# A change to a kernel

A Trainium2 kernel in raw Bass. Each change is traced through the code before it is run; then its result is given, and at the end why.

## The inputs

From the reference program:

~~~python
D_MODEL = 1024
BATCH = 1
SEQ = 256
DEPTH = 2
DEC_BATCH = 8
DEC_SEQ = 8
PAST_LEN = 2048
PAGE_SIZE = 128
PLE_DIM = 256
W_POOL = 512
POOL_WINDOWS = (2, 4, 8, 16)
N_POOL_GROUPS = 4
POOL_GROUP = W_POOL // N_POOL_GROUPS
POOL_BUF = max(POOL_WINDOWS) - 1
W_SCONV = 512
SCONV_K = 3
W_CCONV = 512
CCONV_K = 31
D_FF = 2816
N_BRANCH = 3
IN_COLS = W_POOL + 3 * W_SCONV + 2 * W_CCONV + N_BRANCH * D_MODEL
EPS = 1e-6
kernel_name = "hybrid_pool_shortconv_conformer_decoder_step"
~~~

The reference program's inputs, by name, type and shape:

~~~text
x_prompt: float32 [1, 256, 1024]
x_sample: float32 [8, 8, 1024]
p_prompt: float32 [2, 1, 256, 256]
p_sample: float32 [2, 8, 8, 256]
state_pool: float32 [2, 8, 15, 512]
state_sconv: float32 [2, 8, 2, 512]
state_cconv: float32 [2, 8, 30, 512]
g_f1_pre: float32 [2, 1024]
w_f1_gate: float32 [2, 1024, 2816]
w_f1_up: float32 [2, 1024, 2816]
w_f1_down: float32 [2, 2816, 1024]
g_f1_post: float32 [2, 1024]
g_mix_pre: float32 [2, 1024]
w_in: float32 [2, 1024, 6144]
pool_w: float32 [2, 4, 128, 128]
pool_scale: float32 [2, 512]
w_pool_out: float32 [2, 512, 1024]
sc_conv: float32 [2, 3, 512]
w_sc_out: float32 [2, 512, 1024]
cf_conv: float32 [2, 31, 512]
cf_conv_b: float32 [2, 512]
cf_ln_g: float32 [2, 512]
cf_ln_b: float32 [2, 512]
w_cf_out: float32 [2, 512, 1024]
w_o: float32 [2, 1024, 1024]
g_mix_post: float32 [2, 1024]
g_f2_pre: float32 [2, 1024]
w_f2_gate: float32 [2, 1024, 2816]
w_f2_up: float32 [2, 1024, 2816]
w_f2_down: float32 [2, 2816, 1024]
g_f2_post: float32 [2, 1024]
g_ple_pre: float32 [2, 1024]
w_ple_gate: float32 [2, 1024, 1024]
w_ple_proj: float32 [2, 256, 1024]
g_ple_post: float32 [2, 1024]
g_final: float32 [1024]
~~~

## The kernel

This version passes the check below. Parts that the changes do not touch are left out, as marked.

~~~python
from contextlib import ExitStack
import concourse.bass as bass
from concourse import mybir
F32 = mybir.dt.float32
F32R = mybir.dt.float32r
ALU = mybir.AluOpType
ACT = mybir.ActivationFunctionType
P = 128
DEPTH = 2
D = 1024
DFF = 2816
W = 512
# ... lines 13 to 16 left out
DT, FT, WT, PT = D // P, DFF // P, W // P, PLE // P
EPS = 1e-6
CK, SK, WMAX = 31, 3, 16
CH, SH, AH = CK - 1, SK - 1, WMAX - 1
def padded(h):
    return h + SEQ + NSEQ * (h + SLEN)
PHASES = [("f1_up", FT // 2, DT), ("f1_dn", DT // 2, FT // 2),
# ... lines 24 to 28 left out
PAIRS = {n: p for n, p, _ in PHASES}
HALF = {n: t * P for n, _, t in PHASES}
PAIR0 = {n: sum(p for _, p, _ in PHASES[:i]) for i, (n, _, _) in enumerate(PHASES)}
NPAIR = sum(PAIRS.values())
NHALF = 4 * NPAIR
HMAX = max(HALF.values())
_MOVED = [("f1_up", 4 * PAIRS["f1_up"]), ("glu", 8), ("short", 8), ("pool", 4), ("bgate", 4),
# ... lines 36 to 58 left out
_COLS = [("g_f1_post", DT), ("g_mix_pre", DT), ("g_mix_post", DT), ("g_f2_pre", DT), ("g_f2_post", DT),
# ... lines 60 to 62 left out
NCOL = sum(k for _, k in _COLS)
FIRST_G = DEPTH * NCOL
COUNTS = FIRST_G + DT
NPAR = COUNTS + WT * AH
# ... lines 67 to 70 left out
def trunk(nc, x, par, side, early, w_proj, g_rows, streams, y, states):
    with ExitStack() as ctx:
        def sb(name, cols, dt=F32, where=ctx):
            return where.enter_context(nc.sbuf_tensor(name, [P, *cols], dt))
        def sem(name):
            return ctx.enter_context(nc.semaphore(name))
        raw = sb("raw", [4, HMAX])
        w_hi_sb = sb("w_hi_sb", [4, HMAX], F32R)
        w_lo_sb = sb("w_lo_sb", [4, HMAX], F32R)
# ... lines 80 to 89 left out
        pars = sb("pars", [NPAR])
# ... lines 91 to 102 left out
        pw_lo = sb("pw_lo", [WT * P], F32R)
        with ExitStack() as ffn:
            mid_hi = sb("mid_hi", [FT, T], F32R, ffn)
            mid_lo = sb("mid_lo", [FT, T], F32R, ffn)
        cbuf = sb("cbuf", [WT, padded(CH)])
        sbuf = sb("sbuf", [WT, padded(SH)])
        abuf = sb("abuf", [WT, padded(AH)])
        bg = sb("bg", [WT, T])
        cc = sb("cc", [WT, T])
        y0_hi = sb("y0_hi", [WT, T], F32R)
        y0_lo = sb("y0_lo", [WT, T], F32R)
        y1_hi = sb("y1_hi", [WT, T], F32R)
        y1_lo = sb("y1_lo", [WT, T], F32R)
        win = sb("win", [2, padded(AH)])
        pmf = sb("pmf", [T])
        gate = sb("gate", [DT, T])
        ps = ctx.enter_context(nc.psum_tensor("ps", [P, 8, 512], F32))
        STATB = 7
        bc = ps[:, STATB, 64:64 + T]
        FIRST_BANKS = (4, 5, 6, 3)
        EARLY = 3
        EARLY_W = EARLY * PT * P
        PROJ = (DT - EARLY) * PT * P
        early_hi = y0_hi[:, :, :].rearrange("p k t -> p (k t)")[:, 0:EARLY_W]
# ... lines 127 to 132 stand in the diff
        PROJ_DVE = 3
        PROJ_ACT = DT - EARLY - PROJ_DVE
        POOLW_OUT = (ps[:, 5, 0:T], ps[:, 6, 0:T], bc, ps[:, 0, 0:T])
        LONG_SUM = (ps[:, 4, 0:T], ps[:, 5, 0:T], ps[:, 4, 0:T])
        SHORT_SUM = ps[:, 6, 0:T]
        gain_in = sem("gain_in")
        x_in = [sem(f"x_in{c}") for c in range(DT // 2)]
        pars_in = sem("pars_in")
        first_raw_in = {n: sem(f"first_raw_in{n}") for n in ("0a", "1a", "2a", "3a", "0b", "2b")}
        first_hi = sem("first_hi")
        first_lo = sem("first_lo")
        raw_in = [sem("raw_in0"), sem("raw_in1")]
        early_in = sem("early_in")
        side_in = sem("side_in")
        const_ready = sem("const_ready")
        w_hi = sem("w_hi")
        w_lo = sem("w_lo")
        halves_done = sem("halves_done")
        moved = sem("moved")
        squared = sem("squared")
        f_out = sem("f_out")
        summed = sem("summed")
        stat_full = sem("stat_full")
        root_ready = sem("root_ready")
        rinv_ready = sem("rinv_ready")
        bc_full = sem("bc_full")
        rb_ready = sem("rb_ready")
        par_ready = sem("par_ready")
        step_t = sem("step_t")
        h_ready = sem("h_ready")
        xhi_ready = sem("xhi_ready")
        x0_hi = sem("x0_hi")
        early_proj_in = sem("early_proj_in")
        early_proj_hi = sem("early_proj_hi")
        early_proj_split = sem("early_proj_split")
        early_dve = sem("early_dve")
# ... lines 169 to 224 left out
        y_act = sem("y_act")
        tick = sem("tick")
        SPREAD = ("post1", "post2", "post3", "pre3", "post4")
        WIDE = (None, "pre1", "ln", "pre2")
        PIECE = [slice(0, HALF["f1_up"] // 2), slice(HALF["f1_up"] // 2, HALF["f1_up"])]
        block = ctx.enter_context(nc.Block())
        def v_half(L, ph, pair, j):
            return L * NHALF + 4 * (PAIR0[ph] + pair) + j + 1
        def v_moved(L, ph, n):
            return L * NMOVED + MOVED0[ph] + n + 5
        def v_sq(L, name, m):
            return L * NSQ + (m + 1 if name is None else DT + SQ0[name] + m + 1)
        def v_f(L, n, m):
            return (L * 3 + n) * DT + m + 3
        def v_stat(L, name):
            return L * NSTAT + (1 if name is None else STAT[name] + 2)
        def v_bc(L, name):
            return L * len(SPREAD) + SPREAD.index(name) + 1
        def v_x(L, b, m):
            return DT + L * NX + X0[b] + m + 1
        def v_xhi(L, b, m):
            return DT + L * NXH + XH0[b] + m + (1 if b == "m" else 0)
        def x_over_proj(L, m):
# ... lines 248 to 253 stand in the diff
            return t[:, SEQ:T].rearrange("p (s t) -> p s t", t=SLEN)
        def pad_prompt(t, hist_rows, at):
            return t[:, at:at + SEQ]
        def pad_sample(t, hist_rows, at, n=SLEN):
            return t[:, hist_rows + SEQ:].rearrange("p (s w) -> p s w", w=hist_rows + SLEN)[:, :, at:at + n]
        def part(i, buf, hist_rows, tile, at):
            row = buf[:, tile, :]
            return pad_sample(row, hist_rows, at) if i else pad_prompt(row, hist_rows, at)
        def tok(i, row):
            return sample(row) if i else prompt(row)
        STEP = [ga[:, 0, :], ga[:, 1, :], gb[:, 0, :], gb[:, 1, :]]
        CHASE_SQ = [bg[:, i, :] for i in range(WT)] + [cc[:, i, :] for i in range(WT)]
        cbuf_flat = cbuf[:, :, :].rearrange("p k w -> p (k w)")
        abuf_flat = abuf[:, :, :].rearrange("p k w -> p (k w)")
        HT = [cbuf_flat[:, i * CW:(i + 1) * CW] for i in range(4)] + [abuf_flat[:, 0:CW]]
        HT_ORDER, HT_BANK = (0, 1, 4, 2, 3), {0: 1, 1: 2, 4: 4, 2: 5, 3: 6}
        QT_BANK = (4, 5, 0, 1, 6)
        G_ROW = [hist[:, (2 if c is None else c) * CW:(3 if c is None else c + 1) * CW] for _, c in CHUNKS]
        HG = [bg[:, :, :].rearrange("p k t -> p (k t)")[:, 0:CW], cc[:, :, :].rearrange("p k t -> p (k t)")[:, 0:CW]]
        SQ_OUT = win[:, :, :].rearrange("p k w -> p (k w)")[:, 0:CW]
        SQ_OUT_DVE = cc[:, :, :].rearrange("p k t -> p (k t)")[:, CW:2 * CW]
        LAST = DEPTH - 1
        acc, fold = pmf[:, 0:len(CHUNKS)], meanw
        sbuf_flat = sbuf[:, :, :].rearrange("p k w -> p (k w)")
        H_TAIL, Q_TAIL = [sbuf_flat[:, n * CW:(n + 1) * CW].rearrange("p (m a t) -> p m a t", m=4, a=2) for n in range(2)]
        LAST_SQ = bg[:, :, :].rearrange("p k t -> p (k t)")[:, CW:CW + TPAD]
        def tokens_of(t, tail, m, chunk):
            b, c = CHUNKS[chunk]
            if c is None:
                return tail[:, m, :, :].rearrange("p a t -> p (a t)")
            return t[:, 4 * c + m, b * P:(b + 1) * P]
        POOL_X = (0, 2, 4, 6)
        win_flat = win[:, :, :].rearrange("p k w -> p (k w)")
        SCALED_H = {0: pmf[:, :], 2: pmf[:, :], 4: win_flat[:, 0:T], 6: win_flat[:, T:2 * T]}
        def v_pool_x(L, n, m):
            return (L * 4 + n) * len(POOL_X) + POOL_X.index(m) + 1
        TAILED = ("post1", "post2", "post4")
        @block.sync
        def _(sp):
            def load_x(c):
                k = slice(2 * c, 2 * c + 2)
                sp.dma_start(h[:, k, :], x.rearrange("p (k t) -> p k t", t=T)[:, k, :]).then_inc(x_in[c], 16)
            def load_first(half, cols, signal):
# ... lines 297 to 313 stand in the diff
            load_x(2)
            load_first(0, PIECE[1], first_raw_in["0b"])
            load_x(3)
# ... lines 317 to 322 stand in the diff
                sp.wait_ge(stored, L * 16 + 16)
                sp.sem_inc(tick, 1)
                sp.wait_ge(pw_split, L * 2 + 2)
                sp.dma_start(hist[:, 0:PT * T + WT * P], early[bass.ds(L, 1), :, :].rearrange("a p n -> (a p) n")).then_inc(early_in, 16)
                for ph, n, _ in PHASES:
                    if ph == "f1_dn":
                        sp.wait_ge(pw_split, L * 2 + 4)
                        sp.dma_start(hist[:, 0:sum(HISTORY)],
                                     side[bass.ds(L, 1), :, :].rearrange("a p n -> (a p) n")).then_inc(side_in, 16)
                    if ph == "wo":
                        sp.wait_ge(moved, v_moved(L, "out1", DT - 1))
                        sp.dma_start(early_raw, w_proj[bass.ds(L, 1), :, 0:EARLY_W].rearrange("a p n -> (a p) n")).then_inc(early_proj_in, 16)
# ... lines 335 to 342 stand in the diff
                            load_pair(L, ph, i)
                if L + 1 < DEPTH:
                    load_pair(L + 1, "f1_up", 0)
            sp.wait_ge(stored, 16 * (DEPTH + 1))
            sp.dma_start(hist[:, 0:3 * CW], g_rows).then_inc(rows_in, 16)
            for n, i in enumerate((2, 3, 4)):
                sp.wait_ge(y_dve, n + 1)
                sp.dma_start(y[:, i * CW:(i + 1) * CW], HT[i]).then_inc(stored, 16)
            sp.wait_ge(stored, 16 * (DEPTH + 1 + len(CHUNKS)))
        @block.tensor
        def _(pe):
            WARM_SIG, WARM_ROOT, WARM_X = 6, 3, 9
            WARM_FIRST, WARM_SECOND = 12, 2
            def products(out, w, n, rhs_hi, rhs_lo, start, stop):
                whi, wlo = w_hi_sb[:, w, n:n + P], w_lo_sb[:, w, n:n + P]
                pe.matmul(out, whi, rhs_hi, start=start, stop=False, skip_group_check=True)
                pe.matmul(out, whi, rhs_lo, start=False, stop=False, skip_group_check=True)
                return pe.matmul(out, wlo, rhs_hi, start=False, stop=stop, skip_group_check=True)
            def wait_half(L, ph, pair, j):
                pe.wait_ge(w_lo, v_half(L, ph, pair, j) + 4)
            def pair_of_x(L, ph, pair, moved0, between={}, stat=None, banks_free=False, xl=None, inside={}):
                for j in range(4):
                    wait_half(L, ph, pair, j)
                    if j < 3 and banks_free:
# ... lines 367 to 369 left out
                    for k in range(DT):
                        if xl is not None and j == 0:
# ... lines 372 to 378 left out
            def first_pair(L, ph, xl, new_hi):
# ... lines 380 to 385 left out
                def with_hi(j, k):
                    w = slice(k * P, (k + 1) * P)
                    out = ps[:, FIRST_BANKS[j], 0:T]
                    pe.matmul(out, w_hi_sb[:, j, w], x_hi[:, k, :], start=k == 0, stop=False, skip_group_check=True)
                    pe.matmul(out, w_lo_sb[:, j, w], x_hi[:, k, :], start=False, stop=False, skip_group_check=True)
                def with_lo(j, k):
                    return pe.matmul(ps[:, FIRST_BANKS[j], 0:T], w_hi_sb[:, j, k * P:(k + 1) * P], x_lo[:, k, :],
# ... lines 393 to 421 left out
            def turn_h(i):
                if CHUNKS[i][1] is None:
# ... lines 424 to 473 left out
            def down(L, ph, banks_left, which, n):
                with pe.Fori(0, PAIRS[ph]) as i:
# ... lines 476 to 496 left out
            def very_first_pair():
                def with_hi(j, ks):
                    for k in ks:
                        if j == 0:
                            pe.wait_ge(x_ready, k + 1)
                        whi = w_hi_sb[:, j, k * P:(k + 1) * P]
# ... lines 503 to 505 left out
                def with_lo(j, ks):
                    for k in ks:
                        mm = pe.matmul(ps[:, FIRST_BANKS[j], 0:T], w_lo_sb[:, j, k * P:(k + 1) * P], x_hi[:, k, :],
# ... lines 509 to 519 left out
                for j in range(4):
                    ks = range(DT // 2, DT)
                    pe.wait_ge(w_hi, j + 1)
                    with_hi(j, ks)
                    wait_half(0, "f1_up", 0, j)
# ... lines 525 to 549 left out
            def last_sums():
# ... lines 551 to 553 left out
                for i, (b, c) in enumerate(CHUNKS):
# ... lines 555 to 558 left out
                    mm = pe.matmul(ps[:, STATB, b:b + 1], (fold if c is None else ident)[:, :], acc[:, i:i + 1],
# ... lines 560 to 564 left out
            for L in range(DEPTH):
                if L == 0:
                    very_first_pair()
                else:
                    first_pair(L, "f1_up", L * NX, (3, L - 1, "b4"))
                pair_of_x(L, "f1_up", 1, v_moved(L, "f1_up", 4), banks_free=True,
                          inside={(0, 5): wide_sums} if L else {(0, 2): wide_sums})
                with pe.Fori(2, PAIRS["f1_up"]) as i:
                    pair_of_x(L, "f1_up", i, v_moved(L, "f1_up", 4 * i))
                down(L, "f1_dn", v_moved(L, "f1_up", 4 * PAIRS["f1_up"] - 3), 0, 0)
# ... lines 575 to 641 left out
                pair_of_x(L, "f2_up", 1, v_moved(L, "f2_up", 4), stat="pre2", banks_free=True, inside={(0, 5): wide_sums})
                with pe.Fori(2, PAIRS["f2_up"]) as i:
                    pair_of_x(L, "f2_up", i, v_moved(L, "f2_up", 4 * i))
                down(L, "f2_dn", v_moved(L, "f2_up", 4 * PAIRS["f2_up"] - 3), 1, 2)
                pe.wait_ge(proj_split, L + 1)
                for q in (EARLY, EARLY + 1):
                    project(L, q)
                sums(L, "post3")
                project(L, EARLY + 2)
                spread(L, "post3")
                for q in range(EARLY + 3, DT):
                    project(L, q)
                pe.wait_ge(proj_dve, L * PROJ_DVE + PROJ_DVE)
                first_pair(L, "pg", v_x(L, "b3", -1), (2, L, "b3"))
                pair_of_x(L, "pg", 1, v_moved(L, "pg", 4), stat="pre3", banks_free=True, inside={(0, 1): spread, (2, 0): turn_rest_of_h} if L == LAST else {(0, 1): spread})
                if L < LAST:
                    keep_warm(WARM_SIG)
                    sums(L, "post4")
                    keep_warm(WARM_ROOT)
                    spread(L, "post4")
                    keep_warm(WARM_X, T // 2)
            last_post4()
            last_sums()
        @block.scalar
        def _(act):
            def split(L, ph, pair, j):
                if j % 2 == 0:
# ... lines 669 to 675 stand in the diff
            def finish_root(L, name):
                act.wait_ge(stat_full, v_stat(L, name))
                twice = 4.0 if name in ("post1", "post3") else 1.0
                width = W if name == "ln" else D
                e = eps[:, 1:2] if twice == 4.0 else eps[:, 0:1]
                act.activation(root[:, :], ps[:, STATB, 0:3], ACT.Sqrt, bias=e, scale=twice / width).then_inc(root_ready, 1)
            def wide_root(L, name):
                act.wait_ge(stat_full, v_stat(L, name))
                e, scale = (eps[:, 1:2], 4.0 / D) if name == "post3" else (eps[:, 0:1], 1.0 / (W if name == "ln" else D))
                act.activation((pmf if name == "ln" else rb)[:, :], bc, ACT.Sqrt, bias=e, scale=scale).then_inc(root_ready, 1)
            def keep_rb(L, name):
                act.wait_ge(bc_full, v_bc(L, name))
                act.activation(rb[:, :], bc, ACT.Copy).then_inc(rb_ready, 1)
            def output(src, L, name, m, par, gain):
                square(src, L, name, m, par)
                act.activation(f[:, bass.ds(m, 1), :] if not isinstance(m, int) else f[:, m, :], src, ACT.Copy,
                               scale=cur[:, bass.ds(COL[gain] + m, 1)] if not isinstance(m, int)
                               else cur[:, COL[gain] + m:COL[gain] + m + 1]).then_inc(f_out, 1)
            def last_output(src, L, name, m, par, gain, nxt):
                square(src, L, name, m, par)
                act.activation(f[:, m, :], src, ACT.Copy, scale=cur[:, COL[gain] + m:COL[gain] + m + 1]).then_inc(f_out, 1)
                finish_root(L, name)
                split(*nxt, 3)
            def keep_product(L, q):
                act.wait_ge(proj_done, L * DT + q + 1)
                act.activation(gate[:, q, :], ps[:, PROJ_BANKS[q], 0:T], ACT.Copy).then_inc(early_act if q < EARLY else proj_act, 1)
            def scaled(L, n, m, gain):
                if m == 2:
                    act.wait_ge(x_lo_pool, v_pool_x(L, n, 0))
                act.activation(SCALED_H[m], h[:, m, :], ACT.Copy,
                               scale=cur[:, COL[gain] + m:COL[gain] + m + 1]).then_inc(gh_ready, 1)
            def chase(L, n, pre, gain):
                act.wait_ge(h_ready, L * 4 * DT + n * DT + 1)
                scaled(L, n, 0, gain)
                if n == 1:
                    keep_product(L, 1)
                if n == 2:
                    keep_product(L, DT - 2)
                for m in range(1, DT + 1):
                    if m < DT:
                        act.wait_ge(h_ready, L * 4 * DT + n * DT + m + 1)
                        if n == 2:
                            act.wait_ge(proj_done, x_over_proj(L, m))
                        act.activation(x_hi[:, m, :], h[:, m, :], ACT.Copy,
                                       scale=cur[:, COL[gain] + m:COL[gain] + m + 1]).then_inc(xhi_ready, 1)
                        if m in POOL_X:
                            scaled(L, n, m, gain)
                        if m == 1 and n in (1, 2):
                            keep_product(L, 2 if n == 1 else DT - 1)
                    else:
                        act.wait_ge(h_ready, L * 4 * DT + n * DT + m)
                    act.activation(CHASE_SQ[m - 1], h[:, m - 1, :], ACT.Square).then_inc(squared, 1)
            def keep_turned(n):
                i = HT_ORDER[n]
                act.wait_ge(turned, n + 1)
                act.activation(HT[i], ps[:, HT_BANK[i], :], ACT.Copy).then_inc(h_kept, 1)
            def gain(L, q):
                c = COL["g_ple_post"] + q
# ... lines 734 to 740 stand in the diff
                    keep_turned(1)
                (wide_root if pre in WIDE else finish_root)(L, pre)
                act.preload_act_table(ACT.Sigmoid)
                if pre not in WIDE:
                    keep_rb(L, pre)
                for j in range(n, 3 if ph == "pg" else 4):
                    split(L, ph, 1, j)
            def sigmoid(out, src, L, ph, n):
                act.wait_ge(moved, v_moved(L, ph, n))
                act.activation(out, src, ACT.Sigmoid).then_inc(sig, 1)
            def up_step(L, ph, nxt, pair, prev_pair, split_from=0):
                for j in range(4):
                    if j >= split_from:
                        split(L, nxt, pair, j)
                    if j % 2 == 1:
                        sigmoid(sg[:, j // 2, :], ga[:, j // 2, :], L, ph, 4 * prev_pair + j - 1)
            def down_step(L, ph, nxt, pair, prev_pair, name, gain, last=False):
                for j in range(4):
                    if j >= 2:
                        act.wait_ge(halves_done, v_half(L, ph, prev_pair, j) + 4)
                        if j == 3 and last:
                            last_output(ps[:, 1, 0:T], L, name, DT - 1, 1, gain, (L, nxt, pair))
                            break
                        output(ps[:, j % 2, 0:T], L, name, 2 * prev_pair + j % 2, j % 2, gain)
                    split(L, nxt, pair, j)
            def ffn(L, up, dn, after, name, gain):
                up_step(L, up, up, 1, 0, split_from=4)
                if up == "f1_up":
                    act.wait_ge(early_in, L * 16 + 16)
                    act.activation(p_hi[:, :], p_raw, ACT.Copy).then_inc(pw_hi_ready, 1)
                    act.activation(pw_hi[:, :], pw_raw, ACT.Copy).then_inc(pw_hi_ready, 1)
                with act.Fori(2, PAIRS[up]) as i:
                    up_step(L, up, up, i, i - 1)
                up_step(L, up, dn, 0, PAIRS[up] - 1)
                if up == "f2_up":
                    act.wait_ge(proj_in, L * 16 + 16)
                    act.wait_ge(halves_done, v_half(L, up, PAIRS[up] - 1, 3) + 4)
                    act.activation(proj_hi, proj_raw, ACT.Copy).then_inc(proj_hi_ready, 1)
                act.preload_act_table(ACT.Sqrt)
                with act.Fori(1, PAIRS[dn]) as i:
# ... lines 781 to 783 left out
            def product3(L):
                k = next(tap_of_3, None)
                if k is None:
                    return
                if k == 1:
                    act.wait_ge(hist_in, L * 6 + 2)
                    act.wait_ge(glu_ready, L * WT + WT)
                if k > RING3:
                    act.wait_ge(tap3, L * (CK - 1) + k - RING3)
                c = COL["cf_conv"] + k * WT + 3
                for i in range(2):
                    op = act.activation(tok(i, sg[:, k % RING3, :]), part(i, cbuf, CH, 3, k), ACT.Copy, scale=cur[:, c:c + 1])
                op.then_inc(prod3, 1)
            def gates(L, ph, group, name, m0, nxt, pair):
                for j in range(4):
                    split(L, nxt, pair, j)
                    sigmoid(gate[:, m0 + j, :], ga[:, j % 2, :], L, group, j)
                    product3(L)
            def first_x(m):
                act.activation(x_hi[:, m, :], h[:, m, :], ACT.Copy,
                               scale=pars[:, FIRST_G + m:FIRST_G + m + 1]).then_inc(xhi_ready, 1)
            def first_split(j, cols, come, signal):
                act.wait_ge(come, 16)
                act.activation(w_hi_sb[:, j, cols], raw[:, j, cols], ACT.Copy).then_inc(signal, 1)
            def first_square(m):
# ... lines 809 to 814 stand in the diff
                come = [[first_raw_in[f"{j}a"] for j in range(4)], [first_raw_in["0b"], raw_in[0], first_raw_in["2b"], raw_in[1]]][p]
                return [(j, PIECE[p], come[j], (first_hi, w_hi)[p]) for j in range(4)]
            for p in (0, 1):
                pieces = first_pieces(p)
                for c in (2 * p, 2 * p + 1):
                    act.wait_ge(x_in[c], 16)
                    first_x(2 * c)
                    first_x(2 * c + 1)
                    if c == 2 * p:
                        first_split(*pieces[0])
                for j in (1, 2, 3):
                    first_split(*pieces[j])
# ... lines 827 to 832 stand in the diff
                keep_norm(L, None, "f1_up")
                act.wait_ge(par_ready, L + 1)
                ffn(L, "f1_up", "f1_dn", "glu", "post1", "g_f1_post")
                chase(L, 0, "pre1", "g_mix_pre")
                keep_norm(L, "pre1", "glu")
                for pair in range(2):
                    nxt = [("glu", 1), ("short", 0)][pair]
                    for j in range(4):
                        if pair:
                            split(L, nxt[0], nxt[1], j)
                        if j % 2 == 1:
                            act.wait_ge(moved, v_moved(L, "glu", 4 * pair + j))
                            act.activation(sg[:, j // 2, :], gb[:, j // 2, :], ACT.Sigmoid).then_inc(sig, 1)
                for nxt in (("short", 1), ("pool", 0), ("bgate", 0), ("gate0", 0)):
                    for j in range(4):
                        split(L, *nxt, j)
                        product3(L)
                gates(L, "gate0", "gate0", "gate0", 0, "gate0", 1)
                for j in range(4):
                    split(L, "out0", 0, j)
                    sigmoid(gate[:, 4 + j, :], ga[:, j % 2, :], L, "gate0", 4 + j)
                    product3(L)
                for j in range(4):
                    split(L, "gate1", 0, j)
                    product3(L)
                for j in range(4):
                    split(L, "gate1", 1, j)
                    sigmoid(gate[:, j, :], ga[:, j % 2, :], L, "gate1", j)
                    product3(L)
                for j in range(4):
                    split(L, "out1", 0, j)
                    sigmoid(gate[:, 4 + j, :], ga[:, j % 2, :], L, *(("gate1", 4 + j) if j < 2 else ("gate1b", j - 2)))
                    if j == 1:
                        for g in range(WT):
                            act.wait_ge(poolw_done, L * WT + g + 1)
                            act.activation(y0_hi[:, g, :], POOLW_OUT[g], ACT.Copy,
# ... lines 869 to 871 left out
                for j in range(4):
# ... lines 873 to 877 left out
                    sigmoid(gate[:, j, :], ga[:, j % 2, :], L, "gate2", j)
# ... lines 879 to 887 left out
                for j in range(4):
                    split(L, "out2", 0, j)
                    sigmoid(gate[:, 4 + j, :], ga[:, j % 2, :], L, "gate2", 4 + j)
                    if j < 2:
                        for t in (j, j + 2):
                            act.wait_ge((silu_even, silu_odd)[j], L * 2 + t // 2 + 1)
                            act.activation(y1_hi[:, t, :], cc[:, t, :], ACT.Copy).then_inc(yc_hi, 1)
                for j in range(4):
                    if j < 3:
                        split(L, "wo", 0, j)
                    for m in (2 * j, 2 * j + 1):
                        act.wait_ge(added, L * 2 * DT + DT + m + 1)
                        act.activation(x_hi[:, m, :], f[:, m, :], ACT.Copy).then_inc(xhi_ready, 1)
                act.preload_act_table(ACT.Sqrt)
                split(L, "wo", 0, 3)
                for pair, nxt in ((0, ("wo", 1)), (1, ("f2_up", 0))):
                    for j in range(4):
                        if (pair, j) == (0, 1):
                            act.wait_ge(early_proj_in, L * 16 + 16)
                            act.activation(early_hi, early_raw, ACT.Copy).then_inc(early_proj_hi, 1)
# ... lines 908 to 920 left out
                for m in range(DT):
# ... lines 922 to 924 left out
                    for q in ((m - 1,) if m < 4 else (m - 1, m) if m == 4 else (m,) if m < DT - 1 else ()):
                        if q >= 0:
                            act.wait_ge(ple_out, L * DT + q + 1)
                            square(gate[:, q, :], L, "post4", q, q % 2)
# ... lines 929 to 937 left out
                    act.wait_ge(ple_out, L * DT + DT)
                    gain(L, DT - 1)
                finish_root(L, "post4")
                if nxt_layer:
                    split(*nxt_layer, 3)
                if nxt_layer:
                    chase(L, 3, "pre4", "g_next")
            for i in range(len(CHUNKS) - 1):
                act.wait_ge(h_new, i + 1)
                if i:
                    act.wait_ge(chunk_sq, i)
                act.activation(SQ_OUT, HT[i], ACT.Square, accum_out=acc[:, i:i + 1]).then_inc(chunk_sq, 1)
            finish_root(DEPTH, None)
            act.wait_ge(rinv_ready, v_stat(DEPTH, None))
            for i in range(2):
                act.wait_ge(hg_ready, i + 1)
                b = CHUNKS[i][0]
                act.activation(HG[i], HG[i], ACT.Copy, scale=rinv[:, b:b + 1]).then_inc(y_act, 1)
            for i in range(2):
                act.wait_ge(y_act, i + 1)
                act.dma_start(y[:, i * CW:(i + 1) * CW], HG[i]).then_inc(stored, 16)
            act.wait_ge(stored, 16 * (DEPTH + 1 + len(CHUNKS)))
        @block.vector
        def _(dve):
# ... lines 962 to 968 stand in the diff
                first = isinstance(m, int) and m == 0
                src = sq[:, par, :] if src is None else src
                ends = name in TAILED and isinstance(m, int) and m == DT - 2
                if first:
                    dve.tensor_copy(ssq[:, 0:T], src).then_inc(summed, 1)
                else:
                    dve.wait_ge(summed, v_sq(L, name, m - 1))
                    dve.tensor_tensor(ssq[:, 0:T], ssq[:, 0:T], src, ALU.add).then_inc(summed, 2 if ends else 1)
            def invert(L, name):
                dve.wait_ge(root_ready, v_stat(L, name))
                dve.reciprocal(rinv[:, :], root[:, :]).then_inc(rinv_ready, 1)
            def invert_all(L, name):
                dve.wait_ge(root_ready, v_stat(L, name))
                row = (pmf if name == "ln" else rb)[:, :]
                dve.reciprocal(row, row).then_inc(rinv_ready, 1)
            def keep_product(L, q):
                dve.wait_ge(proj_done, L * DT + q + 1)
                dve.tensor_copy(gate[:, q, :], ps[:, PROJ_BANKS[q], 0:T]).then_inc(early_dve if q < EARLY else proj_dve, 1)
            def ple_h(i):
                c = COL["g_ple_post"] + i
                dve.scalar_tensor_tensor(h[:, i, :], STEP[i % len(STEP)], cur[:, c:c + 1], h[:, i, :], ALU.mult, ALU.add).then_inc(h_ready, 1)
            def boundary(L, n, b, post, pre, gain, nxt):
                g = COL[gain]
                before = L * 4 * DT + n * DT
                def step(i):
# ... lines 994 to 997 left out
                    dve.tensor_tensor(STEP[i % len(STEP)], (f if n < 3 else gate)[:, i, :], bc, ALU.mult).then_inc(step_t, 1)
# ... lines 999 to 1042 left out
                if n == 2:
                    for m in range(5, DT):
                        dve.wait_ge(squared, v_sq(L, pre, m))
                        if m > 5:
                            dve.wait_ge(summed, v_sq(L, pre, m - 2))
                        dve.tensor_tensor(ssq[:, 0:T], CHASE_SQ[4] if m == 5 else ssq[:, 0:T], CHASE_SQ[m], ALU.add
                                          ).then_inc(summed, 5 if m == 5 else 1)
                    dve.wait_ge(summed, v_sq(L, pre, DT - 2))
# ... lines 1051 to 1053 left out
                else:
                    for m in range(DT):
                        if m == DT // 2:
                            split(nxt[0], nxt[1], 1, 0)
                        add_square(L, pre, m, None, CHASE_SQ[m])
            def keep_norm(L, n, pre, ph):
                if pre in WIDE:
                    split(L, ph, 1, 1)
                    split(L, ph, 1, 2)
                    invert_all(L, pre)
                    dve.wait_ge(rinv_ready, v_stat(L, pre))
                else:
                    invert(L, pre)
# ... lines 1067 to 1085 left out
            def ffn(L, up, dn, after, which, name):
                up_step(L, up, which, up, 1, 0, FIRST_BANKS, split_from=3)
                if up == "f1_up":
# ... lines 1089 to 1091 left out
                with dve.Fori(2, PAIRS[up]) as i:
# ... lines 1093 to 1098 left out
                with dve.Fori(2, PAIRS[dn]) as i:
# ... lines 1100 to 1112 left out
            def long_taps(L, n):
                for _ in range(n):
# ... lines 1115 to 1119 left out
                    for i in range(2):
                        src = part(i, cbuf, CH, t, k)
                        before = tok(i, row if t == 3 else LONG_SUM[t])
                        dst = tok(i, row) if k == CK - 1 else before
                        if k == 0:
# ... lines 1125 to 1127 left out
                            dve.tensor_scalar(dst, src, cur[:, c:c + 1], cur[:, b:b + 1], ALU.mult, ALU.add).then_inc(tap, 1)
                        else:
                            dve.wait_ge(tap, L * NTAP + 2 * TAP_AT[k - 1, t] + i + 1)
                            dve.scalar_tensor_tensor(dst, src, cur[:, c:c + 1], before, ALU.mult, ALU.add).then_inc(tap, 1)
            NC3 = (2 * SK + 1) * WT
            def short_conv(L, t):
                dve.wait_ge(cv_ready, L * WT + t + 1)
                for k in range(SK):
                    c = COL["sc_conv"] + k * WT + t
                    for i in range(2):
                        src, before = part(i, sbuf, SH, t, k), tok(i, SHORT_SUM)
                        dst = tok(i, f[:, t, :]) if k == SK - 1 else before
                        if k == 0:
                            if t:
                                dve.wait_ge(c3, L * NC3 + 2 * SK * (t - 1) + 2 * (SK - 1) + i + 1)
                            dve.tensor_scalar(dst, src, cur[:, c:c + 1], None, ALU.mult).then_inc(c3, 1)
                        else:
                            dve.wait_ge(c3, L * NC3 + 2 * SK * t + 2 * (k - 1) + i + 1)
                            dve.scalar_tensor_tensor(dst, src, cur[:, c:c + 1], before, ALU.mult, ALU.add).then_inc(c3, 1)
            def short_gate(L, t):
                dve.wait_ge(c3, L * NC3 + 2 * SK * (t + 1))
                dve.wait_ge(moved, v_moved(L, "bgate", t))
                dve.tensor_tensor(f[:, t, :], f[:, t, :], bg[:, t, :], ALU.mult).then_inc(c3, 1)
            dve.memset(ssq[:, T:TPAD], 0.0).then_inc(w_lo, 4)
            dve.memset(ones[:, :], 1.0).then_inc(moved, 4)
            dve.memset(meanw[:, :], 1.0 / W).then_inc(const_ready, 1)
            dve.memset(eps[:, 0:1], EPS).then_inc(const_ready, 1)
            dve.memset(eps[:, 1:2], 4 * EPS).then_inc(const_ready, 1)
            def first_split(j, cols, ready, value, signal):
                dve.wait_ge(ready, value)
                dve.tensor_tensor(w_lo_sb[:, j, cols], raw[:, j, cols], w_hi_sb[:, j, cols].bitcast(F32),
                                  ALU.subtract).then_inc(signal, 1)
            for p in (0, 1):
                for c in (2 * p, 2 * p + 1):
                    for m in (2 * c, 2 * c + 1):
                        dve.wait_ge(xhi_ready, m + 1)
                        dve.scalar_tensor_tensor(x_lo[:, m, :], h[:, m, :], pars[:, FIRST_G + m:FIRST_G + m + 1],
                                                 x_hi[:, m, :].bitcast(F32), ALU.mult, ALU.subtract).then_inc(x_ready, 1)
                    if c == 2 * p:
                        first_split(0, PIECE[p], (first_hi, w_hi)[p], 1, (first_lo, w_lo)[p])
                for j in (1, 2, 3):
# ... lines 1169 to 1174 stand in the diff
                nxt_layer = (L + 1, "f1_up", 0) if L + 1 < DEPTH else None
# ... lines 1176 to 1183 stand in the diff
                keep_norm(L, 1, "pre1", "glu")
                for n, (ph, pair, nxt) in enumerate([("glu", 0, ("glu", 1)), ("glu", 1, ("short", 0)),
                                                     ("short", 0, ("short", 1)), ("short", 1, ("pool", 0))]):
                    for j in range(4):
                        dve.wait_ge(halves_done, v_half(L, ph, pair, j) + 4)
                        if j % 2 == 0 and n > 0:
                            dve.wait_ge(glu_ready if n < 3 else cv_ready, L * WT + (2 * n - 2 if n < 3 else 0) + j // 2 + 1)
                        move((ga, gb)[j % 2][:, j // 2, :], FIRST_BANKS[j] if n == 0 else j)
                        if n or j >= 3:
                            split(L, *nxt, j)
                        if n >= 1:
                            long_taps(L, 3 if n > 1 else (1, 3, 3, 3)[j])
                dve.wait_ge(hist_in, L * 6 + 6)
                for j in range(4):
                    dve.wait_ge(halves_done, v_half(L, "pool", 0, j) + 4)
                    dve.tensor_tensor(part(0, abuf, AH, j, AH), prompt(ps[:, j, 0:T]), prompt(rb), ALU.mult)
                    dve.tensor_tensor(part(1, abuf, AH, j, AH), sample(ps[:, j, 0:T]), sample(rb), ALU.mult).then_inc(moved, 1)
                    split(L, "bgate", 0, j)
                    long_taps(L, 3)
                for j in range(4):
                    dve.wait_ge(halves_done, v_half(L, "bgate", 0, j) + 4)
                    move(bg[:, j, :], j)
                    split(L, "gate0", 0, j)
                    short_conv(L, j)
# ... lines 1208 to 1211 left out
                for j in range(4):
                    dve.wait_ge(halves_done, v_half(L, "out0", 0, j) + 4)
                    for m in (2 * j, 2 * j + 1):
                        dve.wait_ge(sig, v_sig(L, "gate0", m))
                        dve.tensor_tensor(f[:, m, :], ps[:, m % 4, 0:T], gate[:, m, :], ALU.mult).then_inc(moved, 1)
# ... lines 1217 to 1231 left out
                def add_branch(b, nxt, xlo):
                    for j in range(4):
# ... lines 1234 to 1237 left out
                        for m in (2 * j, 2 * j + 1):
                            dve.wait_ge(sig, v_sig(L, f"gate{b}", m))
# ... lines 1240 to 1242 left out
                            dve.tensor_tensor(gb[:, m % 2, :], ps[:, m % 4, 0:T], gate[:, m, :], ALU.mult).then_inc(moved, 1)
# ... lines 1244 to 1297 left out
                def embed(m):
                    dve.wait_ge(sig, v_sig(L, "pg", m))
                    dve.tensor_tensor(gate[:, m, :], gate[:, m, :], sg[:, m % RING3, :], ALU.mult).then_inc(ple_out, 1)
# ... lines 1301 to 1322 left out
                if L == LAST:
                    dve.tensor_tensor(LAST_SQ[:, 0:T], gate[:, DT - 1, :], gate[:, DT - 1, :], ALU.mult)
                    dve.tensor_tensor(LAST_SQ[:, T:TPAD], gate[:, DT - 1, 2 * P:T], gate[:, DT - 1, 2 * P:T], ALU.mult).then_inc(squared, 1)
                else:
                    dve.tensor_tensor(sq[:, 1, :], gate[:, DT - 1, :], gate[:, DT - 1, :], ALU.mult).then_inc(squared, 1)
# ... lines 1328 to 1344 left out
        def _(pool):
# ... lines 1346 to 1386 left out
            def pooling(L, g):
                n = L * NPS + steps[g]
                w, wide = 2 << g, padded(AH)
                src, s = abuf[:, g, :], 0
                pool.wait_ge(moved, v_moved(L, "pool", g))
                for k in range(g + 1):
                    a, d = 2 * (1 << k) - 1, 1 << k
                    dst = win[:, k % 2, :]
                    pool.tensor_tensor(dst[:, a:wide], src[:, a:wide], src[:, a - d:wide - d], ALU.add).then_inc(pstep, 1)
# ... lines 1396 to 1399 left out
                    src = dst
                c = COUNTS + g * AH
                pool.tensor_tensor(src[:, AH:AH + w - 1], src[:, AH:AH + w - 1], pars[:, c:c + w - 1], ALU.mult).then_inc(pstep, 1)
                s += 1
                wait_alone(pstep, n + s)
                pool.tensor_scalar(src[:, AH:wide], src[:, AH:wide], 1.0 / w, None, ALU.mult).then_inc(pstep, 1)
# ... lines 1406 to 1408 left out
                pool.tensor_tensor(prompt(pmf), pad_prompt(src, AH, AH), pad_prompt(a, AH, AH), ALU.subtract).then_inc(pstep, 1)
                pool.tensor_tensor(sample(pmf), pad_sample(src, AH, AH), pad_sample(a, AH, AH), ALU.subtract).then_inc(pstep, 1)
# ... lines 1411 to 1429 left out
            for L in range(DEPTH):
                tap_of_3 = iter(range(1, CK))
                with pool.Fori(0, PAIRS["f1_up"]) as i:
                    hidden(L, "f1_up", 0, i)
# ... lines 1434 to 1505 left out
                with pool.Fori(0, PAIRS["f2_up"]) as i:
# ... lines 1507 to 1530 left out
def _layout(i):
# ... lines 1532 to 1544 left out
    gate = lambda n: z[:, 6 * WT + n * DT:6 * WT + (n + 1) * DT]
    st["glu"], st["short"] = _slots(pairs(blk(4), blk(5))), _slots(pairs(blk(1), blk(3)))
    st["pool"], st["bgate"] = _slots(blk(0)), _slots(blk(2))
    for n, (b, w) in enumerate(((1, "w_sc_out"), (0, "w_pool_out"), (2, "w_cf_out"))):
        st[f"gate{n}"] = _slots(gate(b))
# ... lines 1550 to 1559 left out
    for l in range(DEPTH):
        src = dict({n: i[n][l] for n, _ in _COLS if n != "g_next"}, g_next=nxt[l])
        blocks += [cols(src[n]) for n, _ in _COLS]
# ... lines 1563 to 1568 left out
    par = np.concatenate(blocks, 1)
# ... lines 1570 to 1585 left out
    arrays = dict(g_rows=rows, x=x, par=par, side=side, early=np.concatenate([p, pw], 2), proj=proj, **{f"w_{k}": v for k, v in st.items()})
    return {f"in_{k}": np.ascontiguousarray(v) for k, v in arrays.items()}
def kernel(**inputs):
# ... lines 1589 to 1601 left out
    for n, (b, c) in enumerate(CHUNKS):
        if c is None:
# ... lines 1604 to 1617 left out
~~~

## The check

Each version is built for the chip and then run in the instruction-level simulator with its race detector on. The run must end, and the outputs must be finite and agree with the reference within bounds. A version can fail by a data race, a semaphore race, a deadlock, NaN or inf, wrong values, a read of memory that it has not written, or a refusal by the build. The simulator fills memory that was never written with NaN and refuses most reads of bytes that still belong to an earlier tile. The race detector takes semaphore waits and drains, with what follows from them, as order. Queue order serves between TensorE's matmuls and transposes, except in the row-tile case below; on another engine it does not order a compute instruction's write after an earlier compute instruction's read, whatever the distance. It also counts as data races, when nothing orders them, two engines on one PSUM bank and 32-partition quadrant, reads included; two matmuls from different row tiles of one tiling mode into one bank and quadrant; and two Pool instructions in which different Q7 cores both read or both write the same 16 partitions, the cores being counted from each operand's start partition. A wait on an engine's compute instruction covers its earlier compute instructions. Most reads of SBUF or PSUM bytes last written under another tensor's name are refused, padding included.

## Change 1, to the kernel above

~~~diff
--- before.py
+++ after.py
@@ -127,6 +127,7 @@
         early_lo = y0_lo[:, :, :].rearrange("p k t -> p (k t)")[:, 0:EARLY_W]
         early_raw = bg[:, :, :].rearrange("p k t -> p (k t)")[:, 0:EARLY_W]
         proj_raw = gate[:, :, :].rearrange("p k t -> p (k t)")[:, EARLY * T:EARLY * T + PROJ]
+        second_raw = gate[:, :, :].rearrange("p k t -> p (k t)")[:, 0:2 * HALF["f1_up"]].rearrange("p (h n) -> p h n", h=2)
         proj_hi = x_hi[:, :, :].rearrange("p k t -> p (k t)")[:, 0:PROJ]
         proj_lo = x_lo[:, :, :].rearrange("p k t -> p (k t)")[:, 0:PROJ]
         PROJ_BANKS = (0, 1, 2, 4, 5, 6, 3, 2)
@@ -248,6 +249,8 @@
             return L * DT + min(DT, EARLY + ((m + 1) * T - 1) // (PT * P) + 1)
         def v_sig(L, name, m):
             return L * NSIG + SIG0[name] + m + 1
+        def second_pair(L, ph, pair, j):
+            return isinstance(pair, int) and (L, ph, pair) == (0, "f1_up", 1) and j < 2
         def prompt(t):
             return t[:, 0:SEQ]
         def sample(t):
@@ -297,17 +300,15 @@
                 n = HALF["f1_up"]
                 src = streams["f1_up"][half // 2, :, :].rearrange("p (h n) -> p h n", h=2)
                 sp.dma_start(raw[:, half, cols], src[:, half % 2, cols]).then_inc(signal, 16)
-            def load_pair(L, ph, pair):
+            def load_pair(L, ph, pair, slots=(0, 1)):
                 src = streams[ph]
-                for s in range(2):
+                for s in slots:
                     sp.wait_ge(w_lo, L * NHALF + 4 * (PAIR0[ph] + pair) + 2 * s + 2)
                     row = (L * PAIRS[ph] + pair) * 2 + s
                     sp.dma_start(raw[:, 2 * s:2 * s + 2, 0:HALF[ph]],
                                  src[bass.ds(row, 1), :, :].rearrange("a p (h n) -> (a p) h n", h=2)
                                  ).then_inc(raw_in[s], 16)
-            sp.dma_start(pars[:, FIRST_G:FIRST_G + DT], par[:, FIRST_G:FIRST_G + DT]).then_inc(gain_in, 16)
             load_x(0)
-            load_first(0, PIECE[0], first_raw_in["0a"])
             load_x(1)
             for j in (1, 2, 3):
                 load_first(j, PIECE[0], first_raw_in[f"{j}a"])
@@ -317,6 +318,8 @@
             load_first(1, PIECE[1], raw_in[0])
             load_first(2, PIECE[1], first_raw_in["2b"])
             load_first(3, PIECE[1], raw_in[1])
+            n = HALF["f1_up"]
+            sp.dma_start(second_raw, streams["f1_up"][2, :, :].rearrange("p (h n) -> p h n", h=2)).then_inc(raw_in[0], 16)
             sp.dma_start(pars[:, 0:FIRST_G], par[:, 0:FIRST_G]).then_inc(pars_in, 16)
             sp.dma_start(pars[:, COUNTS:NPAR], par[:, COUNTS:NPAR]).then_inc(pars_in, 16)
             for L in range(DEPTH):
@@ -335,8 +338,10 @@
                     if ph == "f2_dn":
                         sp.wait_ge(moved, v_moved(L, "out2", DT - 1))
                         sp.dma_start(proj_raw, w_proj[bass.ds(L, 1), :, EARLY_W:].rearrange("a p n -> (a p) n")).then_inc(proj_in, 16)
+                    if L == 0 and ph == "f1_up":
+                        load_pair(L, ph, 1, slots=(1,))
                     if n > 2:
-                        with sp.Fori(1 if ph == "f1_up" else 0, n) as i:
+                        with sp.Fori(0 if ph != "f1_up" else 1 if L else 2, n) as i:
                             load_pair(L, ph, i)
                     else:
                         for i in range(n):
@@ -669,7 +674,8 @@
                     act.wait_ge(raw_in[j // 2], (L * NPAIR + PAIR0[ph] + pair + 1) * 16)
                 act.wait_ge(halves_done, v_half(L, ph, pair, j))
                 n = HALF[ph]
-                act.activation(w_hi_sb[:, j, 0:n], raw[:, j, 0:n], ACT.Copy).then_inc(w_hi, 1)
+                src = second_raw if second_pair(L, ph, pair, j) else raw
+                act.activation(w_hi_sb[:, j, 0:n], src[:, j, 0:n], ACT.Copy).then_inc(w_hi, 1)
             def square(src, L, name, m, par):
                 act.wait_ge(summed, v_sq(L, name, m - 2))
                 act.activation(sq[:, par, :], src, ACT.Square).then_inc(squared, 1)
@@ -734,7 +740,7 @@
                 act.activation(f[:, q, :], gate[:, q, :], ACT.Copy, scale=cur[:, c:c + 1]).then_inc(gained, 1)
             def keep_norm(L, pre, ph):
                 n = 2 if ph == "pg" else 3
-                for j in range(n):
+                for j in range(2 if pre is None and L == 0 else 0, n):
                     split(L, ph, 1, j)
                 if ph == "pg" and L == LAST:
                     keep_turned(0)
@@ -809,6 +815,9 @@
                 if m >= 2:
                     act.wait_ge(summed, m - 1)
                 act.activation(sq[:, m % 2, :], h[:, m, :], ACT.Square).then_inc(squared, 1)
+            act.dma_start(pars[:, FIRST_G:FIRST_G + DT], par[:, FIRST_G:FIRST_G + DT]).then_inc(gain_in, 16)
+            first = streams["f1_up"][0, :, :].rearrange("p (h n) -> p h n", h=2)
+            act.dma_start(raw[:, 0, PIECE[0]], first[:, 0, PIECE[0]]).then_inc(first_raw_in["0a"], 16)
             act.preload_act_table(ACT.Sqrt)
             act.wait_ge(gain_in, 16)
             def first_pieces(p):
@@ -827,6 +836,8 @@
             act.wait_ge(const_ready, 6)
             for m in range(DT):
                 first_square(m)
+                if m in (3, 7):
+                    split(0, "f1_up", 1, m // 4)
             for L in range(DEPTH):
                 tap_of_3 = iter(range(1, CK))
                 nxt_layer = (L + 1, "f1_up", 0) if L + 1 < DEPTH else None
@@ -962,7 +973,8 @@
             def split(L, ph, pair, j):
                 dve.wait_ge(w_hi, v_half(L, ph, pair, j))
                 n = HALF[ph]
-                dve.tensor_tensor(w_lo_sb[:, j, 0:n], raw[:, j, 0:n], w_hi_sb[:, j, 0:n].bitcast(F32),
+                src = second_raw if second_pair(L, ph, pair, j) else raw
+                dve.tensor_tensor(w_lo_sb[:, j, 0:n], src[:, j, 0:n], w_hi_sb[:, j, 0:n].bitcast(F32),
                                   ALU.subtract).then_inc(w_lo, 1)
             def add_square(L, name, m, par, src=None):
                 dve.wait_ge(squared, v_sq(L, name, m))
@@ -1169,6 +1181,8 @@
                     first_split(j, PIECE[p], (first_hi, w_hi)[p], j + 1, (first_lo, w_lo)[p])
             for m in range(DT):
                 add_square(0, None, m, m % 2)
+                if m == 4:
+                    split(0, "f1_up", 1, 0)
             dve.wait_ge(pars_in, 32)
             for L in range(DEPTH):
                 todo = iter(TAPS)
@@ -1176,8 +1190,6 @@
                 dve.wait_ge(x_ready, L * NX + DT)
                 dve.tensor_copy(cur[:, :], pars[:, bass.ds(L * NCOL, NCOL)]).then_inc(par_ready, 1)
                 dve.wait_ge(par_ready, L + 1)
-                if L == 0:
-                    split(0, "f1_up", 1, 0)
                 keep_norm(L, 0, None, "f1_up")
                 ffn(L, "f1_up", "f1_dn", "glu", 0, "post1")
                 boundary(L, 0, "b1", "post1", "pre1", "g_mix_pre", (L, "glu", 0))
~~~

### Trace

1. The diff, hunk by hunk.
   - `second_raw`: a view of `gate`, columns 0 to 2047, shaped [P, 2, 1024].
   - `second_pair`: true only for layer 0, `f1_up`, integer pair 1, j 0 or 1.
   - SP prologue: `load_pair` gains `slots`; the gain DMA and the "0a" DMA leave SP.
   - SP: a new DMA of stream row 2 into `second_raw`, raising `raw_in[0]` by 16.
   - SP loop: layer 0 loads only slot 1 of pair 1, then runs pairs from 2.
   - ACT `split`: reads `second_raw` or `raw`.
   - ACT `keep_norm`: starts at j = 2 for the first norm.
   - ACT prologue: issues the gain DMA (`gain_in`) and the "0a" DMA.
   - ACT squares: `split(0, "f1_up", 1, 0)` after m = 3 and j = 1 after m = 7.
   - DVE `split`: same source choice.
   - DVE: split of half 0 moves to after `add_square` m = 4, out of the layer loop.

2. Does `second_raw` fit, and is it free? SEQ is 256 and the decode part 8 × 8 = 64, so T = 320 and `gate` has 8 × 320 = 2560 columns; 2 × 1024 = 2048 fits. `gate` follows the released `mid_hi` and `mid_lo` space, which is 2 × 22 × 320 = 14080 columns. The tensors before `gate` take 2360 + 1352 + 1820 + 1280 + 1280 + 4 × 1280 + 910 + 320 = 14442 columns. Hence `gate` begins beyond `mid`, and FFN writes to `mid` do not touch it. The view carries the name `gate`, and the DMA writes exactly the bytes later read.

3. Which rows reach which half? Pair 1 has rows 2 and 3. The new DMA takes `streams["f1_up"][2, :, :]` for halves 0 and 1; `load_pair(0, "f1_up", 1, slots=(1,))` computes row (0 + 1) × 2 + 1 = 3 into `raw[:, 2:4]`. Its wait is `w_lo` ≥ 4 + 2 + 2 = 8: the memset's 4 plus the four first splits. Both old readers of slots 2 and 3 have finished by then, since DVE's subtraction follows ACT's copy.

4. Pair 2 at the loop start: slot 0 waits `w_lo` ≥ 4 × 2 + 2 = 10, reached after DVE's pair-1 halves 0 and 1. The first-pair reads of `raw` halves 0 and 1 ended at 5 and 6. The refill of `raw` is therefore late enough. For layer 1 the loop starts at 1 as before.

5. Can ACT's earlier splits deadlock? `split(0, "f1_up", 1, 0)` needs `raw_in[0]` ≥ (1 + 1) × 16 = 32 and `halves_done` ≥ 5. The first half of pair 0 gives 0 + 1 + 4 = 5. That half needs the first hi and lo splits and `x_ready`, all produced before the square loops on both ACT and DVE. At m = 7, j = 1 needs 6, and raw data is already covered by the j = 0 wait. DVE's half 0 waits `w_hi` ≥ 5, which ACT raises after square 3 and before square 4; DVE has by then only add_squares that ACT feeds. `add_square(4)` needs square 4, which follows the split and waits `summed` ≥ 3. No cycle appears.

6. Are all pair-1 halves split once? ACT: 0 and 1 in the square loop, 2 in the first loop of `keep_norm`, 3 in the last. DVE: 0 after m = 4, then `split(L, ph, 1, 1)` and 2 in `keep_norm`, and `split_from=3` in `up_step`. Order of `w_hi` and `w_lo` stays 0, 1, 2, 3. The removed DVE split took only its own `w_hi` wait along.

7. The moved DMAs: ACT issues gain and "0a" before its `act.wait_ge(gain_in, 16)`. Each has its own semaphore, one increment of 16 and a wait of 16. ACT is a legal HWDGE issuer, and DVE reads the gain only after `xhi_ready`, which follows ACT's wait. This closes.

8. Now `raw_in[0]`. Its increments: `load_first(1, PIECE[1], raw_in[0])` gives 16; the new `sp.dma_start(second_raw, ...).then_inc(raw_in[0], 16)` gives another 16. Between them SP runs `load_first(2, PIECE[1], first_raw_in["2b"])` and `load_first(3, PIECE[1], raw_in[1])`, with no wait at all. Before the change, the second increment came from `load_pair`, after `sp.wait_ge(w_lo, 6)`; that value needs DVE's first split of half 1, hence ACT's copy of it, hence the wait of 16 already passed.

9. Who waits at 16? In `first_pieces(1)`, `come[1]` is `raw_in[0]`, and `first_split` runs `act.wait_ge(come, 16)` before copying `raw[:, 1, PIECE[1]]`. Is the increment that meets it fixed? The Trainium skill's DMA page says completion is not FIFO per issuing engine, and that two in-flight DMAs sharing a semaphore let a wait for the first pass on the second's early engine increments, while part of the first has not landed. Issue order on SP therefore does not close it.

10. Does another line delay the second DMA? SP has no wait in its prologue before it, and `second_raw` needs no prior reader. Could ACT already be past the wait by then? ACT reaches it only after `x_in[2]`, `x_in[3]` and other pieces, with nothing linking that point back to SP. So the two increments stand unordered with the wait of 16. The later wait of 32 needs both and is sound.

11. Consequence: the copy of half 1's second piece, and DVE's subtraction behind it, may also touch `raw` while its DMA is writing. That data hazard follows from the ambiguous wait. Another shared early semaphore, `pars_in`, is waited only at 32, its full total, and so has no such ambiguity.

12. Weighing: layout, rows, slot reuse and ordering of splits close. The fault is the wait at 16 on `raw_in[0]`, which two concurrent DMAs can meet; it exists on every schedule as an unordered increment, at the start of the kernel. The forecast is a report of a semaphore race, with the data race on `raw` as its companion.

Verdict before the run: it fails with a semaphore race (chance of passing: 10 in 100).

### Result

The version failed with a semaphore race.

~~~text
SemaphoreRace: Activation (I-7027) waits for semaphore $114 raw_in0 >= 16, which can be met by SP (I-60) (incremented it to 16) and also by SP (I-63) (incremented it to 32): on hardware the wait may pass after either.
~~~

## Trying a fix

Steps 8 to 10 found this: I-7027 is ACT's wait for `raw_in0 >= 16`, I-60 the `load_first(1, PIECE[1], raw_in[0])` transfer, I-63 the added `second_raw` one. The second increment must follow the first; an SP wait between them supplies that and keeps every count.

~~~diff
--- before.py
+++ after.py
@@ -320,4 +320,5 @@
             load_first(3, PIECE[1], raw_in[1])
             n = HALF["f1_up"]
+            sp.wait_ge(raw_in[0], 16)
             sp.dma_start(second_raw, streams["f1_up"][2, :, :].rearrange("p (h n) -> p h n", h=2)).then_inc(raw_in[0], 16)
             sp.dma_start(pars[:, 0:FIRST_G], par[:, 0:FIRST_G]).then_inc(pars_in, 16)
~~~

The `second_raw` increment now follows the completed first increment, which ACT's wait for 16 counts, so it is safe for that wait. SP waits only on its own earlier DMA, so no cycle arises. The next increment, for pair 2, needs `w_lo` at 10, past ACT's wait for 32. `raw_in[1]` is guarded by `w_lo` at 8, and `pars_in` is awaited at its total. A hidden fault could remain in the earlier splits or in left-out uses of `gate`. Chance of passing: 86 in 100.

The patched version passed the check.

The run confirms that the SP wait removes the reported race and that the count closes without a deadlock; the patched version was not run on a chip. The patch cures the fault. It gives up the overlap of the half-1 piece with the `second_raw` transfer, and it also holds back both `pars` loads. Its own semaphore for that piece, with the later `raw_in[0]` counts lowered, would avoid this.

## Why change 1 failed

The deciding rule is on the Trainium skill's DMA page: two DMAs in flight that share one semaphore can let the wait for the first pass early, on the second's engine increments. Before the change, `load_pair` held its DMA behind `w_lo` ≥ 6, a value reached only after ACT had met the wait for 16. By that page a chip could copy stale bytes too; not run.

The trace in hindsight. Steps 8 to 10 decided it, and the result settles that doubt as stated. The recounts hold: 14442 columns before `gate` against 14080, slot waits 8 and 10, and the old guard `w_lo` ≥ 6. Step 5's absence of a cycle leans on matrix-engine lines that are partly left out; the patched version keeps those early splits and ran to its end. The message names the semaphore race alone; the data race on `raw` that step 12 forecast as its companion is not reported in it. The hazard on `raw` named in step 11 is absent from the patched version, because 16 on `raw_in[0]` can now come only from the half-1 piece.

To carry over. When a DMA is moved ahead of the wait that used to hold it back, check every lower-valued wait on its semaphore: if an earlier DMA's increment can still be in flight, either wait for that increment before issuing the later DMA, or give each its own semaphore and recount the later wait values.
